# A change to a kernel

A Trainium2 kernel in raw Bass. Each change is traced through the code before it is run; then its result is given, and at the end why.

## The inputs

From the reference program:

~~~python
D_MODEL = 1024
BATCH = 1
SEQ = 1024
DEPTH = 2
DEC_BATCH = 8
DEC_SEQ = 8
PAST_LEN = 1024
PAGE_SIZE = 128
HEAD_DIM = 64
NSA_HEADS = 8
NSA_KV_HEADS = 2
NSA_GROUP = NSA_HEADS // NSA_KV_HEADS
NSA_WIDTH = NSA_HEADS * HEAD_DIM
KV_WIDTH = NSA_KV_HEADS * HEAD_DIM
NSA_COLS = NSA_WIDTH + 6 * KV_WIDTH + 3 * NSA_HEADS
RWKV_HEADS = 8
RWKV_WIDTH = RWKV_HEADS * HEAD_DIM
MIX_WIDTH = NSA_WIDTH + RWKV_WIDTH
DECAY_LORA = 64
ICLR_LORA = 64
GATE_LORA = 128
RW_COLS = 3 * RWKV_WIDTH + DECAY_LORA + ICLR_LORA + GATE_LORA
RW_SPLITS = (RWKV_WIDTH, RWKV_WIDTH + DECAY_LORA, 2 * RWKV_WIDTH + DECAY_LORA,
             3 * RWKV_WIDTH + DECAY_LORA, 3 * RWKV_WIDTH + DECAY_LORA + ICLR_LORA)
IN_COLS = NSA_COLS + RW_COLS
CMP_BLOCK = 32
CMP_STRIDE = 16
CMP_HIDDEN = 256
SEL_BLOCK = 64
SEL_TOPK = 8
N_LOCAL_BLOCKS = 2
WINDOW = 256
QUERY_BLOCK = 128
D_FF = 2752
CONV_WIDTH = 3
ROPE_THETA = 10000.0
NORM_EPS = 1e-6
GN_EPS = 64e-5
NEG_BIG = -1e30
~~~

The reference program's inputs, by name, type and shape:

~~~text
x_prompt: float32 [1, 1024, 1024]
x_sample: float32 [8, 8, 1024]
cache_kv: float32 [2, 80, 128, 4, 2, 64]
page_table: int32 [8, 8]
state_win: float32 [2, 8, 256, 2, 2, 64]
state_wkv: float32 [2, 8, 8, 64, 64]
state_shift: float32 [2, 8, 1792]
state_conv: float32 [2, 8, 2, 2752]
norm_mix: float32 [2, 1024]
w_in: float32 [2, 1024, 3096]
cmp_pe: float32 [2, 2, 32, 64]
cmp_w1: float32 [2, 2, 2048, 256]
cmp_w2: float32 [2, 2, 256, 64]
rw_mu: float32 [2, 1792]
rw_w0: float32 [2, 512]
rw_w_b: float32 [2, 64, 512]
rw_a0: float32 [2, 512]
rw_a_b: float32 [2, 64, 512]
rw_g_b: float32 [2, 128, 512]
rw_k_k: float32 [2, 512]
rw_k_a: float32 [2, 512]
rw_r_k: float32 [2, 8, 64]
rw_gn_w: float32 [2, 512]
rw_gn_b: float32 [2, 512]
w_out: float32 [2, 1024, 1024]
norm_ffn: float32 [2, 1024]
ffn_w_gate: float32 [2, 1024, 2752]
ffn_w_up: float32 [2, 1024, 2752]
ffn_conv_w: float32 [2, 3, 2752]
ffn_conv_b: float32 [2, 2752]
ffn_w_down: float32 [2, 2752, 1024]
norm_final: float32 [1024]
~~~

## The kernel

This version passes the check below. Parts that the changes do not touch are left out, as marked.

~~~python
from contextlib import ExitStack, contextmanager
import itertools
import math
import numpy as np
import concourse.bass as bass
from concourse import mybir
F32 = mybir.dt.float32
F32R = mybir.dt.float32r
I32 = mybir.dt.int32
ALU = mybir.AluOpType
ACT = mybir.ActivationFunctionType
AX = mybir.AxisListType
P = 128
# ... lines 14 to 23 left out
HD = 64
# ... lines 25 to 33 left out
SCALE = HD ** -0.5
NEG = -1e30
GROUPS = [(0, 384), (384, 384), (768, 320)]
BANK = 512
E05 = math.exp(-0.5)
_W = [("ident", P), ("ones", P), ("blk", P), ("gmask", P), ("gmask_s", P), ("lev", 6 * CH),
# ... lines 40 to 47 left out
def constants():
    c = np.zeros((P, CW), np.float32)
    def put(name, a):
        o, w = CO[name]
        a = np.asarray(a, np.float32).reshape(a.shape[0], -1)
        c[:a.shape[0], o:o + w] = a
    p = np.arange(P)
    put("ident", np.eye(P))
    put("ones", np.ones((P, P)))
    put("blk", p[:, None] // 64 == p[None, :] // 64)
# ... lines 58 to 120 left out
    for n, after in zip(nums, nums[1:] + [None]):
# ... lines 122 to 132 left out
_NUMBER = itertools.count()
class Scope(ExitStack):
# ... lines 135 to 137 left out
    def sb(self, name, shape, dt=F32, side=None):
        return self.enter_context(self.nc.sbuf_tensor(f"{name}_{next(_NUMBER)}", shape, dt, side=side))
    def place(self, base, tiles):
        out = []
        for name, shape in tiles:
            out.append(self.nc.alloc_sbuf_tensor_at(f"{name}_{next(_NUMBER)}", shape, F32, offset=base))
            base += math.prod(shape[1:]) * 4
        return out
    def shared(self, tiles):
        size = max(math.prod(shape[1:]) * 4 for _, shape, _ in tiles)
        self.sb("shared", [P, size // 4], F32, "right")
        return [self.nc.alloc_sbuf_tensor_at(f"{name}_{next(_NUMBER)}", shape, dt, offset=self.nc.sbuf_top) for name, shape, dt in tiles]
def ds(start, size):
    return bass.ds(start, size)
def bc(ap, n):
    return ap.unsqueeze(len(ap.shape)).to_broadcast([*ap.shape, n])
def mid(ap, n):
    return ap.unsqueeze(1).to_broadcast([ap.shape[0], n, ap.shape[1]])
def f32(ap):
    return ap.bitcast(F32)
CHUNK = 2
# ... lines 159 to 161 left out
UNITS = [(hp, g) for g in range(3) for hp in range(4)]
FEATURE_STEPS = 4 * len(UNITS)
AHEAD = 4
def alternate(nsa, features):
    done = 0
    for i in range(1, NSA_STEPS + 1):
        next(nsa)
        while done < FEATURE_STEPS and done * (NSA_STEPS - AHEAD) < FEATURE_STEPS * i:
            next(features)
            done += 1
    assert next(nsa, "end") == "end" and next(features, "end") == "end"
def projections(nc, ps, cst, cbuf, ptab, carried, l, first, first_in, qT, ksT, kwT, vs, vw, gate, wend, kcz, vcz, A, O, X):
    nf = len(F_ORDER)
    names = ("x_in0 x_in1 x_in2 x_in3 x_in4 g_in const_in in_misc w_in0 w_in1 w_in2 w_hi w_ready x_hi x_split squared acc_done summed sums_read rooted rs_ready rs9_ready rs9_scaled products "
             "raw_copied scaled edges mixed0 mixed raw_read sent0 sent1 shift_kept tanned "
             "n_done n_copied n_turned n_kept ta_done rotated gates_made kv_kept0 kv_kept1 kv_kept2 "
             "rk_in0 rk_in1 z_done gates_ready picked sq_ready sq_done spread cum_ready prev_ready decays ak_ready guarded kr_rooted recip_ready k_ready "
             "kkn_ready kka_ready out_ready pool_out f_kept rk_kept vec1 seed")
    with Scope(nc) as sc, stage(nc, names) as (
            block, x_in0, x_in1, x_in2, x_in3, x_in4, g_in, const_in, in_misc, w_in0, w_in1, w_in2, w_hi, w_ready, x_hi, x_split, squared, acc_done, summed, sums_read, rooted, rs_ready, rs9_ready, rs9_scaled, products,
            raw_copied, scaled, edges, mixed0, mixed, raw_read, sent0, sent1, shift_kept, tanned,
            n_done, n_copied, n_turned, n_kept, ta_done, rotated, gates_made, kv_kept0, kv_kept1, kv_kept2,
            rk_in0, rk_in1, z_done, gates_ready, picked, sq_ready, sq_done, spread, cum_ready, prev_ready, decays, ak_ready, guarded, kr_rooted, recip_ready, k_ready,
# ... lines 185 to 190 stand in the diff
        wl = sc.sb("pr_wl", [P, 2, KD * 280], F32R)
        work = sc.sb("pr_work", [P, 4 * NT])
        raw = work[:, 0:2 * NT].rearrange("p (u t) -> p u t", u=2)
        xm = work[:, 2 * NT:4 * NT].rearrange("p (u t) -> p u t", u=2)
        sq = raw
        rsm = sc.sb("pr_rsm", [P, 2, NB, NQ + 1])
        rs9 = sc.sb("pr_rs9", [P, TT])
# ... lines 198 to 203 left out
        vec = sc.sb("pr_vec", [P, 4, 4])
        vk = sc.sb("pr_vk", [P, 4])
        restart = sc.sb("pr_restart", [P, 448])
        cs = sc.sb("pr_cs", [P, TT, 64])
        kvt = sc.sb("pr_kvt", [P, 3, 256])
        tb = sc.sb("pr_tb", [P, 4, P])
# ... lines 210 to 226 stand in the diff
            i, k, kt = pieces[j]
            if i < nf:
                return w_raw[:, j % 3, :].rearrange("p (k m) -> p k m", k=KD)
            w = NSA_GROUPS[i - nf][1]
            return w_raw[:, j % 3, 0:2 * w].rearrange("p (k m) -> p k m", k=2)
        def weights(tile, i):
# ... lines 233 to 245 left out
        def load_unit(sp, n):
            hp, grp = UNITS[n]
            o, w = GROUPS[grp]
            for i, f in enumerate((hp, hp + 4)):
                sp.dma_start(f_in[:, n % 2, i, 0:w], X["xmT"][f, :, o:o + w]).then_inc(rk_in[n % 2], 16)
        def store_unit(sp, n):
            hp, grp = UNITS[n]
# ... lines 253 to 255 left out
            sp.dma_start(X["rk"][hp, :, o:o + w], f_rk[:, 0:w]).then_inc(rk_kept, 16)
            sp.wait_ge(out_ready, n + 1)
            sp.dma_start(X["arbk"][c:c + w // CH, :, hp].rearrange("c p n -> p c n"), f_out[:, 0:w // CH].rearrange("p c a t -> p c (a t)")).then_inc(f_kept, 16)
# ... lines 259 to 262 left out
        def nsa_sync(sp):
            for s in range(NSA_STEPS):
# ... lines 265 to 268 left out
                if 0 <= d < len(NSA_GROUPS) * TT:
                    n, t = divmod(d, TT)
                    m = tokens(t)
                    rows = slice(t * P, t * P + m)
                    if n < 3:
                        sp.wait_ge(rotated, 2 * d + 2)
                        dst = O["kvrows"][l, rows, 256 * n:256 * n + 256] if n < 2 else X["winr"][rows, :]
# ... lines 276 to 282 left out
        def features_sync(sp):
            for n, (hp, grp) in enumerate(UNITS):
# ... lines 285 to 299 left out
        def _(sp):
# ... lines 301 to 356 left out
        def _(pool):
            def split_piece(j):
# ... lines 359 to 368 left out
                for c in range(kt // CHUNK):
                    k, kr = slice(k0 + c * CHUNK, k0 + (c + 1) * CHUNK), slice(c * CHUNK, (c + 1) * CHUNK)
                    pool.tensor_copy(hi[:, k, :], src[:, kr, :]).then_inc(w_hi, 1)
                    pool.wait_ge(w_hi, chunk0[j] + c + 1)
                    pool.tensor_tensor(lo[:, k, :], src[:, kr, :], f32(hi[:, k, :]), ALU.subtract).then_inc(w_ready, 1)
# ... lines 374 to 379 left out
            def features_pool():
                for n, (hp, grp) in enumerate(UNITS):
# ... lines 382 to 398 left out
        def nsa_tensor(pe):
            def turn(d):
# ... lines 401 to 408 left out
                for i in range(1 if n < 3 else 2):
                    mm = pe.transpose(ps[:, b + i * P:b + i * P + m], kvt[0:m, d % 3, i * P:(i + 1) * P], cst["ident"][0:m, 0:m])
# ... lines 411 to 427 left out
        def features_tensor(pe):
            for n, (hp, grp) in enumerate(UNITS):
# ... lines 430 to 434 left out
                    pe.wait_ge(gates_ready, 2 * n)
                for half in range(2):
                    m = pe.matmul(ps[:, (5 + half) * BANK:(5 + half) * BANK + w], lora[64 * half:64 * half + 64, hp * P:(hp + 1) * P],
                                  wa[64 * half:64 * half + 64, o:o + w], start=True, stop=True)
                m.then_inc(z_done, 1)
                yield
                yield
# ... lines 442 to 452 stand in the diff
        def _(pe):
            def rows_of(i, k):
                high, low = weights(wh, i), weights(wl, i)
                bank = 3 * (i % 2)
                for j, (w, x) in enumerate(((high, xh), (high, xl), (low, xh))):
                    for b, (o, cols) in enumerate(GROUPS):
                        m = pe.matmul(ps[:, (bank + b) * BANK:(bank + b) * BANK + cols], w[:, k, :], x[:, k, o:o + cols],
# ... lines 460 to 473 left out
            for b, (o, w) in zip(sum_banks, GROUPS):
                pe.matmul(ps[:, b * BANK:b * BANK + w], cst["ones"], rs[:, o:o + w], start=True, stop=True)
            for t in range(TT):
                w = tokens(t)
                m = pe.matmul(ps[0:w, 6 * BANK + 400 + t:6 * BANK + 401 + t], rs[:, t * P:t * P + w], cst["ones"][:, 0:1], start=True, stop=True)
            m.then_inc(summed, 1)
            for i in range(2 if l == 0 else 0, nf):
# ... lines 481 to 484 left out
                if i - 3 in K_TILES:
                    q = K_TILES.index(i - 3)
                    pe.wait_ge(picked, 2)
                    pe.wait_ge(sq_ready, q + 1)
                    for g, at in enumerate(SPANS):
                        m = pe.matmul(ps[32 * g:32 * g + 32, 7 * BANK:7 * BANK + 384], pick[:, 6 - 2 * q:38 - 2 * q], sqk[:, at:at + 384], start=(q == 0), stop=(q == 3))
# ... lines 491 to 536 left out
        def features_scalar(act):
            for n, (hp, grp) in enumerate(UNITS):
# ... lines 539 to 551 left out
                act.activation(f_sw[:, 0:w], ps[:, 5 * BANK:5 * BANK + w], ACT.Sigmoid, bias=vec[:, 0, hp:hp + 1]).then_inc(gates_ready, 1)
                act.activation(a, ps[:, 6 * BANK:6 * BANK + w], ACT.Sigmoid, bias=vec[:, 1, hp:hp + 1]).then_inc(gates_ready, 1)
# ... lines 554 to 566 left out
        def _(act):
# ... lines 568 to 582 left out
            for i in range(nf):
# ... lines 584 to 601 left out
                if i == nf - 3:
                    act.wait_ge(guarded, 1)
                    act.activation(kr[0:96, :], kr[0:96, :], ACT.Sqrt).then_inc(kr_rooted, 1)
# ... lines 605 to 608 left out
        def nsa_vector(dve):
            for s in range(NSA_STEPS):
                if s < len(NSA_GROUPS) * TT:
# ... lines 612 to 614 left out
                    x = kvt[0:m, s % 3, 0:heads * HD].rearrange("p (h e d) -> p h e d", h=heads, e=2)
# ... lines 616 to 625 left out
                    dve.tensor_tensor(x1, ta, tc, ALU.subtract).then_inc(rotated, 1)
                    dve.tensor_tensor(x2, td, te, ALU.add).then_inc(rotated, 1)
                yield
        def features_vector(dve):
            def removals(n):
                hp, grp = UNITS[n]
# ... lines 632 to 635 left out
                if grp < 2:
                    dve.tensor_copy(wend[:, hp, 6 * grp:6 * grp + 6], f_w[:, CH - 1:w:CH])
                else:
                    dve.tensor_copy(wend[:, hp, 12:NCH], f_w[:, CH - 1:256:CH])
                    dve.tensor_copy(wend[:, hp, NCH:NCH + NB], f_w[:, 256 + NQ - 1:w:NQ])
                dve.wait_ge(kka_ready, n + 1)
                for e in range(2):
                    hf = slice(64 * e, 64 * e + 64)
                    m = dve.tensor_tensor(f_out[hf, 0:c, 2 + e, :], parts(f_kk[n % 2])[hf], parts(f_wi)[hf], ALU.mult)
                m.then_inc(out_ready, 1)
            for n, (hp, grp) in enumerate(UNITS):
# ... lines 647 to 659 left out
                dve.tensor_tensor(f_sw[:, 0:w], f_cum[:, 0:w], f_sw[:, 0:w], ALU.subtract).then_inc(prev_ready, 1)
# ... lines 661 to 664 left out
                dve.tensor_scalar(f_k2[:, 0:w], a, vec[:, 3, hp:hp + 1], vk[:, hp:hp + 1], ALU.mult, ALU.add).then_inc(ak_ready, 1)
# ... lines 666 to 670 left out
                dve.wait_ge(spread, n + 1)
                dve.scalar_tensor_tensor(out=kk, in0=k_in, scalar=vec[:, 2, hp:hp + 1], in1=ps[:, 7 * BANK:7 * BANK + w], op0=ALU.mult, op1=ALU.mult).then_inc(kkn_ready, 1)
# ... lines 673 to 675 left out
                for e in range(2):
                    hf = slice(64 * e, 64 * e + 64)
# ... lines 678 to 685 left out
        def _(dve):
            dve.memset(rs9[:, :], 1.0).then_inc(rs9_scaled, 1)
            dve.memset(pick[:, :], 0.0).then_inc(picked, 1)
            if l == 0:
                dve.wait_ge(g_in, 16)
                for k in range(KD):
                    dve.wait_ge(x_hi, k + 1)
                    dve.scalar_tensor_tensor(out=xl[:, k, :], in0=xr[k % 5], scalar=g[:, k:k + 1], in1=f32(xh[:, k, :]), op0=ALU.mult, op1=ALU.subtract).then_inc(x_split, 1)
# ... lines 694 to 701 left out
            dve.wait_ge(rs9_scaled, 1)
            dve.tensor_scalar(rs9[:, 0:TT - 1], ps[:, 6 * BANK + 400:6 * BANK + 400 + TT - 1], 1.0 / D, 1e-6, ALU.mult, ALU.add)
            dve.tensor_scalar(rs9[0:NS, TT - 1:TT], ps[0:NS, 6 * BANK + 400 + TT - 1:6 * BANK + 400 + TT], 1.0 / D, 1e-6, ALU.mult, ALU.add)
            for b, (o, w) in zip(sum_banks, GROUPS):
                m = dve.tensor_scalar(rs[:, o:o + w], ps[:, b * BANK:b * BANK + w], 1.0 / D, 1e-6, ALU.mult, ALU.add)
            m.then_inc(sums_read, 1)
            dve.memset(raw[:, :, 0:1], 0.0)
# ... lines 709 to 715 stand in the diff
            dve.reciprocal(rs9[:, :], rs9[:, :]).then_inc(rs9_ready, 1)
            dve.reciprocal(rs[:, :], rs[:, :]).then_inc(rs_ready, 1)
            dve.wait_ge(rs_ready, 1)
            for i, f in enumerate(F_ORDER):
                u = i % 2
                to = wa[:, :] if i == 0 else xm[:, u, :]
                dve.wait_ge(raw_copied, i + 1)
# ... lines 723 to 734 left out
                dve.tensor_tensor(to[:, 0:SEQ], raw[:, u, 0:SEQ], raw[:, u, 1:SEQ + 1], ALU.subtract)
                dve.tensor_tensor(xs, rsm[:, u, :, 0:NQ], rq, ALU.subtract).then_inc(mixed0, 1)
# ... lines 737 to 739 left out
                dve.scalar_tensor_tensor(out=xs, in0=xs, scalar=mu[:, f:f + 1], in1=rq, op0=ALU.mult, op1=ALU.add).then_inc(mixed, 1)
                dve.wait_ge(mixed, i + 1)
                dve.sem_inc(raw_read, 1)
                if i == nf - 4:
                    dve.wait_ge(sq_done, 4)
                    dve.tensor_scalar(kr[0:96, :], ps[0:96, 7 * BANK:7 * BANK + U], 1e-24, None, ALU.max).then_inc(guarded, 1)
# ... lines 746 to 755 stand in the diff
SCAN_STEPS = 19 * PAIRS
SAMPLE_STEPS = 4 + 16 * NB + 9
LEAD = 10
ROWS_IN = 16 * (PAGES + 3)
def turns(scan, sample, chunk):
    done = 0
    for i in range(1, SCAN_STEPS + 1):
        if i <= LEAD:
            next(chunk)
        next(scan)
        while done * (SCAN_STEPS - LEAD) < SAMPLE_STEPS * (i - LEAD):
            next(sample)
            done += 1
    assert next(scan, "end") == "end" and next(sample, "end") == "end" and next(chunk, "end") == "end"
def scan_with_samples(nc, ps, cst, l, first, first_in, early, early_in, rows_early_in, scan_kept, wend, kcz, vcz, qT, gate, ptab, A, O, X):
    HALF = (slice(0, 64), slice(64, 128))
    OTHER = (slice(64, 128), slice(0, 64))
# ... lines 773 to 785 left out
    with Scope(nc) as sc, stage(nc, f"{scan_names} {sample_names} {chunk_names}") as (block, *sems):
# ... lines 787 to 801 left out
        base = nc.sbuf_base
        region = sc.sb("sc_region", [P, 13600])
        kvp2, kvc, kt, ksT, wT = sc.place(base, (("sa_kvp", [P, 2, 4, 1024]), ("sa_kvc", [P, 4, 4, P]), ("sa_kt", [P, 4, 8, 64]), ("sa_ksT", [P, 2, 512]), ("sa_wT", [P, 272])))
        (_, _, eG, eAT, eCT, eXX, eys, ep1, ebkr, eUV, eGV, eyo, eAM, eS8, emasks) = sc.place(base, (
            ("sc_arbk_at", [P, 4, 4, CH]), ("sc_vT_at", [P, 4, CH]), ("sc_G", [P, 2, 4, P]), ("sc_AT", [P, 4, CH]), ("sc_CT", [P, LEVELS, 4, CH]),
            ("sc_XX", [P, 2, 4, CH]), ("sc_ys", [P, 4, CH]), ("sc_p1", [P, 4, 64]), ("sc_bkr", [P, 4, P]), ("sc_UV", [P, 2, 4, 64]), ("sc_GV", [P, 2, 4, 64]),
            ("sc_yo", [P, 4, 64]), ("sc_AM", [P, 2, 4, NB, CH]), ("sc_S8", [P, 4, NB, 64]), ("sc_masks", [P, sum(w for _, w in parts)])))
# ... lines 809 to 814 left out
        egmask, seqt, seqp = (eoff[name] for name, _ in parts)
        w1 = sc.sb("cp_w1", [P, 2, 16, 256])
        w2 = sc.sb("cp_w2", [P, 2, 2, HD])
# ... lines 818 to 840 left out
        vc = sc.sb("sa_vc", [64, 2, HD])
# ... lines 842 to 855 left out
        o2 = sc.sb("sa_o", [64, 2, HD])
# ... lines 857 to 899 left out
        def chunk_tensor(pe):
# ... lines 901 to 907 left out
            for h in range(4):
                pe.transpose(ps[:, BC + h * P:BC + (h + 1) * P], earbk[:, h, 2:4, :].rearrange("p a t -> p (a t)"), cst["ident"])
            for h in range(4):
                for e in range(2):
                    o = BD + e * 256 + h * 64
                    m = pe.matmul(ps[OTHER[e], o:o + 64], evT[:, h, :], cst["ident"][:, 64 * e:64 * e + 64], start=True, stop=True)
# ... lines 914 to 1022 left out
        def chunk_vector(dve):
# ... lines 1024 to 1067 left out
            for h, b in enumerate((BA, BD, BC, BB)):
# ... lines 1069 to 1071 left out
                dve.tensor_tensor(eS8[:, h], eS8[:, h], bc(wend[:, h, NCH:NCH + NB], 64), ALU.mult).then_inc(e_s_ready, 1)
# ... lines 1073 to 1098 left out
        def scan_tensor(pe):
            pe.wait_ge(zeroed, 1)
            for p in range(PAIRS):
                u = p % 2
                for s in range(2):
# ... lines 1104 to 1124 left out
                    for h in range(4):
                        pe.transpose(ps[:, tb + h * P:tb + (h + 1) * P], arbk[:, u, s, h, 2:4, :].rearrange("p a t -> p (a t)"), cst["ident"])
                    for h in range(4):
                        for e in range(2):
                            o = vb + e * 256 + h * 64
                            m = pe.matmul(ps[OTHER[e], o:o + 64], vT[:, u, s, h, :], cst["ident"][:, 64 * e:64 * e + 64], start=True, stop=True)
# ... lines 1131 to 1338 left out
        def sample_tensor(pe):
# ... lines 1340 to 1342 left out
            for c in range(NB + 1):
                u = c % 2
                kvp, wk, kn, wn = kvp2[:, u], wk2[:, u], kn2[:, u], wn2[:, u]
                for i in range(2):
# ... lines 1347 to 1354 left out
                    for kg in (2 * i, 2 * i + 1):
                        for n in range(4):
                            o = (4 + kg) * BANK + n * P
                            m = pe.transpose(ps[:, o:o + P], kvc[:, n, kg, :], cst["ident"])
                    m.then_inc(k_turned, 1)
                    yield
                for kv in range(2):
                    for half in range(2):
                        b = (4 + 2 * kv + half) * BANK
                        for part in range(2):
# ... lines 1365 to 1372 left out
                            if c == 0 and kv == 0 and half == 0 and part == 0:
                                pe.wait_ge(weighed, 32)
                                for n in range(4):
                                    m = pe.matmul(ps[:, BD + n:BD + n + 1], wsum[:, n * P:(n + 1) * P], cst["ones"][:, 0:1], start=True, stop=True)
# ... lines 1377 to 1379 left out
                if c < NB:
                    pe.wait_ge(row_in[u], ROWS_IN * (c // 2 + 1))
                    for e in range(2):
                        pe.wait_ge(hid_ready, 4 * c + e + 1)
                        for n in range(4):
                            o = (4 + e) * BANK + n * P
                            m = pe.transpose(ps[:, o:o + P], kvp[:, n, e * 512 + 256:e * 512 + 384], cst["ident"])
                        m.then_inc(sel_turned, 1)
                    pe.wait_ge(hid_ready, 4 * c + 3)
                    for n in range(2):
                        pe.transpose(ps[:, BC + n * P:BC + (n + 1) * P], wk[:, n, 0:P], cst["ident"])
                    pe.transpose(ps[:, BC + 256:BC + 264], wn[:, 0:P], cst["ident"][0:8, 0:8])
                    pe.transpose(ps[:, BC + 264:BC + 272], kn[:, 0:P], cst["ident"][0:8, 0:8]).then_inc(win_turned, 1)
# ... lines 1393 to 1426 left out
                pe.transpose(ps[0:64, BC + 320:BC + 384], pg[:, 1:65], cst["ident"][0:64, 0:64])
                for n in range(2):
                    pe.transpose(ps[:, BC + n * 64:BC + n * 64 + 64], sw[:, n * P:(n + 1) * P], cst["ident"][0:64, 0:64])
                pe.transpose(ps[0:8, BC + 128:BC + 192], sw[:, 256:264], cst["ident"][0:64, 0:64]).then_inc(p_turned, 1)
# ... lines 1431 to 1437 left out
                for n in range(2):
                    for g in range(2):
                        pe.matmul(oo[g], pwT[:, n, 32 * g:32 * g + 32], wk[:, n, P + g * HD:P + (g + 1) * HD], start=(n == 0), stop=False)
                for g in range(2):
                    m = pe.matmul(oo[g], pwT[0:8, 2, 32 * g:32 * g + 32], wn[:, P + g * HD:P + (g + 1) * HD], start=False, stop=True)
# ... lines 1443 to 1447 left out
                for n in range(8):
                    pe.transpose(ps[:, BA + n * 64:BA + n * 64 + 64], s_[:, n * P:(n + 1) * P], cst["ident"][0:64, 0:64])
                pe.transpose(ps[0:8, BB:BB + 64], s_[:, 1024:1032], cst["ident"][0:64, 0:64]).then_inc(s_turned, 1)
# ... lines 1451 to 1453 left out
                for n in range(8):
                    e, pp = n // 4, n % 4
                    for g in range(2):
                        pe.matmul(oo[g], pT[:, n, 32 * g:32 * g + 32], kvp[:, pp, e * 512 + 384 + g * HD:e * 512 + 384 + (g + 1) * HD], start=(n == 0), stop=False)
                for g in range(2):
                    m = pe.matmul(oo[g], pT[0:8, 8, 32 * g:32 * g + 32], kn[:, P + g * HD:P + (g + 1) * HD], start=False, stop=True)
# ... lines 1460 to 1533 left out
        def sample_vector(dve):
            step = Chain(dve, chain_sem)
            dve.memset(pg[:, :], 0.0)
            dve.memset(kcz[:, :], 0.0)
            dve.memset(vcz[:, :], 0.0)
# ... lines 1539 to 1546 left out
            step(dve.tensor_reduce(gsel[:, :, :].rearrange("p b c -> p (b c)"), gv, AX.X, ALU.add))
            yield
            for c in range(NB + 1):
# ... lines 1550 to 1567 left out
                if c == NB:
                    for g in range(2):
                        hf = slice(64 * g, 64 * g + 64)
                        dve.tensor_copy(kcz[hf, hf], ps[hf, BD:BD + 64])
                        dve.tensor_copy(vcz[hf, hf], ps[hf, BD + 64:BD + 128]).then_inc(kc_kept, 1)
# ... lines 1573 to 1578 left out
                step(dve.tensor_reduce(st[:, 0:1], ps[0:64, BD + 256:BD + 319], AX.X, ALU.max))
# ... lines 1580 to 1592 left out
                step(dve.tensor_reduce(im[:, :], pg[:, 1:69].rearrange("p (s c) -> p s c", c=4), AX.X, ALU.add))
# ... lines 1594 to 1606 left out
                for e in range(2):
                    dve.tensor_tensor_reduce(out=s_[:, e * 512:(e + 1) * 512].rearrange("p (s t) -> p s t", s=16),
                                             in0=ps[0:64, (4 + e) * BANK:(5 + e) * BANK].rearrange("p (s t) -> p s t", s=16),
                                             in1=bc(sel[:, 0, 0:16], 32), scale=-SCALE, scalar=3e38, op0=ALU.add, op1=ALU.min, accum_out=st[:, 8 + e:9 + e])
                step(dve.tensor_tensor_reduce(out=s_[:, 1024:1032], in0=s_[:, 1024:1032], in1=sel[:, 0, 16:17].to_broadcast([64, 8]), scale=-SCALE,
                                              scalar=3e38, op0=ALU.add, op1=ALU.min, accum_out=st[:, 10:11]))
                dve.tensor_reduce(st[:, 12:13], st[:, 8:11], AX.X, ALU.min).then_inc(s_masked, 1)
# ... lines 1614 to 1657 left out
        def _(sp):
# ... lines 1659 to 1699 left out
        def _(pe):
            turns(scan_tensor(pe), sample_tensor(pe), chunk_tensor(pe))
        @block.scalar
        def _(act):
            turns(scan_scalar(act), sample_scalar(act), chunk_scalar(act))
        @block.vector
        def _(dve):
            turns(scan_vector(dve), sample_vector(dve), chunk_vector(dve))
        @block.gpsimd
        def _(pool):
            turns(scan_pool(pool), sample_pool(pool), chunk_pool(pool))
FPART = 8
class WeightRing:
# ... lines 1713 to 1719 left out
    def borrow(self, tiles):
        out, o = [], self.base
        for name, shape in tiles:
            out.append(self.nc.alloc_sbuf_tensor_at(f"{name}_{next(_NUMBER)}", shape, F32, offset=o))
            o += math.prod(shape[1:]) * 4
        assert o <= self.base + 4 * KD * P * 4
        return out
FF_ORDER = (*range(FF - 2), FF - 1, FF - 2)
# ... lines 1728 to 1743 left out
def load_weights(sp, ring, l, j, A):
    kind, n, f0, kt = dense_products()[j]
    if kind == "both":
        for c, w in ((0, A["w_gate"]), (HD, A["w_up"])):
            sp.dma_start(ring.raw[:, j % ring.RAW, :, c:c + HD], w[l, n, :, :, 0:HD]).then_inc(ring.w_in[j % ring.RAW], 16)
# ... lines 1749 to 1755 left out
    elif f0 + kt == FF:
        for half in range(2):
            sp.dma_start(ring.raw[HD * half:HD * half + HD, j % ring.RAW, kt - 1, :], A["w_down"][l, n, 0:HD, FF - 1, :]).then_inc(ring.w_in[j % ring.RAW], 16)
# ... lines 1759 to 1782 left out
def blend(attention, compressed, output, first=False):
    done_c = done_o = 0
    for i in range(ATTENTION_STEPS):
        if first:
            next(attention)
            assert not 1 <= i <= len(ITEMS) or done_c >= 7 * (T_ORDER.index(ITEMS[i - 1][0]) + 1) or ITEMS[i - 1][2]
        for _ in range(2 if i < 6 else 1):
            if done_c < COMPRESSED_STEPS:
                next(compressed)
                done_c += 1
        while done_o * (ATTENTION_STEPS - 6 - OUTPUT_FROM) < OUTPUT_STEPS * min(i + 1 - OUTPUT_FROM, ATTENTION_STEPS - 6 - OUTPUT_FROM):
            next(output)
            done_o += 1
        if not first:
            next(attention)
        if 0 <= i < len(ITEMS):
            assert done_c >= 7 * (T_ORDER.index(ITEMS[i][0]) + 1) or ITEMS[i][2]
    assert next(attention, "end") == "end" and next(compressed, "end") == "end" and next(output, "end") == "end"
def prompt_mixing(nc, ps, cst, l, early, early_in, rows_early_in, scan_kept, home, ring, mixT, kcz, vcz, qT, ksT, kwT, vs, vw, gate, A, X):
# ... lines 1802 to 1806 left out
    with Scope(nc) as sc, stage(nc, f"{attention_names} {compressed_names} {output_names}") as (block, *sems):
# ... lines 1808 to 1825 left out
        sc.sb("cm_apart", [P, (home + EARLY_AT - nc.sbuf_base) // 32 * 8])
        assert nc.sbuf_base == home + EARLY_AT
# ... lines 1828 to 1854 left out
        def attention_sync(sp):
            for _ in range(ATTENTION_STEPS):
                yield
        def attention_tensor(pe):
            def scores(i):
# ... lines 1860 to 1865 left out
                for g in range(2):
                    b, hf = score_bank(i, g), slice(64 * g, 64 * g + 64)
# ... lines 1868 to 1876 left out
            def transposes(i):
                n = ITEMS[i][4]
                for g in range(2):
# ... lines 1880 to 1883 left out
                    for a in range(n):
                        m = pe.transpose(ps[:, b + a * P:b + (a + 1) * P], s[:, i % LAG, g, a * P:(a + 1) * P], cst["ident"])
                    m.then_inc(turned, 1)
            def values(i):
# ... lines 1888 to 1890 left out
                if br and r == 0:
# ... lines 1892 to 1894 left out
                    pe.matmul(ps[:, OUTB:OUTB + BANK], vcz[:, :], ptc[:, k, :], start=True, stop=False)
# ... lines 1896 to 1938 left out
        def attention_vector(dve):
            step = Chain(dve, chain_a)
            def mask(i):
# ... lines 1942 to 1947 left out
                for g in range(2):
# ... lines 1949 to 1956 left out
                    else:
                        dve.tensor_tensor_reduce(out=x.rearrange("p (s d) -> p s d", d=64), in0=ps[:, b:b + w].rearrange("p (s d) -> p s d", d=64),
                                                 in1=bc(selm[:, t, g, 2 * a:2 * (a + n)], 64), scale=-SCALE, scalar=3e38,
# ... lines 1960 to 1990 left out
        def compressed_sync(sp):
            for _ in range(COMPRESSED_STEPS):
                yield
        def compressed_tensor(pe):
            for k, t in enumerate(T_ORDER):
                if k:
                    pe.wait_ge(ptc_kept, k)
                for r in range(R4):
                    m = pe.matmul(ps[:, CB + r * P:CB + (r + 1) * P], qT[:, r, t * P:(t + 1) * P], kcz[:, :], start=True, stop=True)
# ... lines 2000 to 2003 left out
                for r in range(R4):
                    m = pe.transpose(ps[:, CB + r * P:CB + (r + 1) * P], cg[:, r * P:(r + 1) * P], cst["ident"])
# ... lines 2006 to 2021 left out
        def compressed_vector(dve):
            step = Chain(dve, chain_c)
            dve.memset(pgb[:, :, :], 0.0).then_inc(padded, 1)
            for k, t in enumerate(T_ORDER):
                yield
                if k == 0:
                    dve.wait_ge(early_in, early_count)
                    dve.tensor_copy(identr[:, :], cst["ident"]).then_inc(causal_ready, 1)
# ... lines 2030 to 2035 left out
                dve.tensor_reduce(m8[:, 0, :], heads(cs), AX.X, ALU.max).then_inc(c_max, 1)
# ... lines 2037 to 2039 left out
                step(dve.tensor_reduce(m8[:, 1, :], heads(cs), AX.X, ALU.add))
# ... lines 2041 to 2043 left out
                dve.tensor_tensor(heads(cs), heads(cs), bc(m8[:, 1, :], 64), ALU.mult).then_inc(p_ready, 1)
                yield
                dve.wait_ge(p_ready, k + 1)
                step(dve.tensor_reduce(pgb[:, :, 1:65], cs[:, :].rearrange("p (r g c) -> p g c r", r=R4, g=2), AX.X, ALU.add))
                step(dve.tensor_reduce(im[:, :, :], pgb[:, :, 1:65].rearrange("p g (s c) -> p g s c", c=4), AX.X, ALU.add))
                step(dve.tensor_tensor(im[:, :, :], im[:, :, :], pgb[:, :, 0:61:4], ALU.add))
                step(dve.tensor_tensor(im[:, :, :], im[:, :, :], mid(K["keep"][:, t * 16:(t + 1) * 16], 2), ALU.mult))
                step(dve.tensor_tensor(im[:, :, :], im[:, :, :], mid(K["add"][:, t * 16:(t + 1) * 16], 2), ALU.add))
# ... lines 2052 to 2061 left out
        def compressed_pool(pool):
            for k, t in enumerate(T_ORDER):
                yield
                pool.wait_ge(c_max, k + 1)
                pool.tensor_tensor(heads(cs), heads(cs), bc(m8[:, 0, :], 64), ALU.subtract).then_inc(c_sub, 1)
# ... lines 2067 to 2071 left out
                pool.tensor_tensor(heads(cg), heads(cs), bc(gate[:, t * 24:t * 24 + 8], 64), ALU.mult).then_inc(gated, 1)
# ... lines 2073 to 2091 left out
        def output_tensor(pe):
            for i in range(TT + 2 + 3):
                if i < TT:
# ... lines 2095 to 2097 left out
                    for hp in range(4):
                        m = pe.matmul(ps[0:n, OB + 8 * i:OB + 8 * i + 8], rk[:, hp, i * P:i * P + n], rk8[:, hp, :], start=(hp == 0), stop=(hp == 3))
# ... lines 2100 to 2102 left out
            for j in range(TT):
# ... lines 2104 to 2114 left out
                for hp in range(4):
                    m = pe.transpose(ps[:, OB + hp * P:OB + hp * P + n], o[0:n, hp * P:(hp + 1) * P], cst["ident"][0:n, 0:n])
# ... lines 2117 to 2120 left out
            for r in range(R4):
                m = pe.transpose(ps[:, OB + r * NS:OB + (r + 1) * NS], os_[:, r * P:(r + 1) * P], cst["ident"][0:NS, 0:NS])
# ... lines 2123 to 2157 left out
        def output_vector(dve):
            step = Chain(dve, chain_o)
            def scale(j):
                n = tokens(j)
                dve.tensor_tensor(heads(y[0:n, j, :]), heads(y[0:n, j, :]), bc(var[0:n, j, :], HD), ALU.mult).then_inc(scaled_y, 1)
            step(dve.memset(var[:, :, :], 1.0))
            for i in range(TT + 2):
                if i < TT:
                    n = tokens(i)
                    dve.wait_ge(y_in[i], 16)
                    step(dve.tensor_reduce(mean[0:n, i, :], heads(y[0:n, i, :]), AX.X, ALU.add))
                    dve.tensor_scalar(mean[0:n, i, :], mean[0:n, i, :], 1.0 / HD, None, ALU.mult).then_inc(mean_ready, 1)
                if 0 <= i - 2:
# ... lines 2171 to 2173 left out
                    dve.tensor_reduce(var[0:n, j, :], heads(sq[0:n, j % 2, :]), AX.X, ALU.add).then_inc(summed_y, 1)
                yield
            dve.wait_ge(summed_y, TT)
            dve.tensor_scalar(var[:, :, :], var[:, :, :], 1.0 / HD, 64e-5, ALU.mult, ALU.add).then_inc(var_ready, 1)
# ... lines 2178 to 2198 left out
        def output_pool(pool):
            step = Chain(pool, chain_p)
            def weigh(j, part):
# ... lines 2202 to 2215 left out
                step(pool.tensor_tensor(heads(vj), heads(vj), bc(bonus[0:n, j, :], HD), ALU.mult))
            for i in range(TT + 2):
                if i < TT:
                    n = tokens(i)
                    pool.wait_ge(mean_ready, i + 1)
                    pool.tensor_tensor(heads(y[0:n, i, :]), heads(y[0:n, i, :]), bc(mean[0:n, i, :], HD), ALU.subtract).then_inc(centred, 1)
# ... lines 2222 to 2235 left out
        def _(sp):
# ... lines 2237 to 2254 left out
        def _(pe):
            blend(attention_tensor(pe), compressed_tensor(pe), output_tensor(pe), first=True)
        @block.scalar
        def _(act):
            blend(attention_scalar(act), compressed_scalar(act), output_scalar(act), first=True)
        @block.vector
        def _(dve):
            blend(attention_vector(dve), compressed_vector(dve), output_vector(dve), first=True)
        @block.gpsimd
        def _(pool):
            blend(attention_pool(pool), compressed_pool(pool), output_pool(pool), first=True)
def dense_layer(nc, ps, cst, l, ring, mixT, mixl, home, carried, A, O, X):
# ... lines 2267 to 2273 left out
    with Scope(nc) as sc, stage(
            nc, "x_in0 x_in1 stored0 stored1 g_in conv_in sent w_hi w_ready products taken mix_hi mix_split added x_hi x_split squared acc_done summed sums_read "
                "rooted rs_ready gate_scaled edges conv0 conv1 conv_done silu_done weighed h_done h_hi h_split zeroed normed spread copied third_added third_squared third_summed gained", ring.w_in) as (
            block, x_in0, x_in1, stored0, stored1, g_in, conv_in, sent, w_hi, w_ready, products, taken, mix_hi, mix_split, added, x_hi, x_split, squared, acc_done, summed, sums_read,
            rooted, rs_ready, gate_scaled, edges, conv0, conv1, conv_done, silu_done, weighed, h_done, h_hi, h_split, zeroed, normed, spread, copied, third_added, third_squared, third_summed, gained):
# ... lines 2279 to 2287 left out
        before = sc.sb("de_before", [P, FF, NB, 2])
        co = sc.sb("de_co", [P, FF, NB + 1, 2])
        r9 = sc.sb("de_r9", [P, 16])[:, 0:TT]
        sc.sb("de_apart", [P, (home - nc.sbuf_base) // 32 * 8])
        assert nc.sbuf_base == home
# ... lines 2293 to 2299 left out
        def _(sp):
# ... lines 2301 to 2343 left out
        def _(pool):
            for j, (kind, n, f0, kt) in enumerate(jobs):
# ... lines 2346 to 2349 left out
                for i in range(kt // CHUNK):
                    k = slice(i * CHUNK, (i + 1) * CHUNK)
                    pool.tensor_copy(hi[:, k, :], raw[:, k, :]).then_inc(w_hi, 1)
                    pool.wait_ge(w_hi, chunks[j] + i + 1)
                    pool.tensor_tensor(lo[:, k, :], raw[:, k, :], f32(hi[:, k, :]), ALU.subtract).then_inc(w_ready, 1)
        @block.tensor
        def _(pe):
            def sums():
                for i, (o, w) in enumerate(GROUPS):
                    b = (5 + i) * BANK
                    m = pe.matmul(ps[:, b:b + w], cst["ones"], rs[:, o:o + w], start=True, stop=True)
# ... lines 2361 to 2388 left out
            if last:
                for t in range(TT):
# ... lines 2391 to 2393 left out
                    m = pe.matmul(ps[0:w, 7 * BANK + 400 + t:7 * BANK + 401 + t], rs[:, t * P:t * P + w], cst["ones"][:, 0:1], start=True, stop=True)
                m.then_inc(summed, 1)
                pe.wait_ge(rs_ready, 2)
                for t in range(TT):
                    w = min(P, NT - t * P)
                    o = (5 + t // 3) * BANK + t % 3 * P
                    m = pe.transpose(ps[:, o:o + w], r9[0:w, t:t + 1].to_broadcast([w, P]), cst["ident"][0:w, 0:w])
                m.then_inc(spread, 1)
        @block.scalar
        def _(act):
# ... lines 2404 to 2406 left out
            for j, (kind, n, f0, kt) in enumerate(jobs):
# ... lines 2408 to 2416 left out
                elif kind == "down" and f0 == closing:
# ... lines 2418 to 2442 left out
                    if last and n == KD - 1:
                        act.wait_ge(sums_read, 2)
                        act.activation(r9[:, :], r9[:, :], ACT.Sqrt).then_inc(rooted, 1)
                        act.wait_ge(spread, 1)
                        act.copy(rs[:, 384:768], ps[:, 6 * BANK:6 * BANK + 384])
                        act.copy(rs[:, 768:NT], ps[:, 7 * BANK:7 * BANK + 320]).then_inc(copied, 1)
                elif kind in ("up", "both"):
                    rows, q = slice(0, HD if kind == "both" else P), FF_ORDER.index(n)
                    act.wait_ge(conv_done, q + 1)
                    act.activation(c[rows, :], c[rows, :], ACT.Silu).then_inc(silu_done, 1)
# ... lines 2453 to 2455 left out
                    act.copy(hh[rows, n - f0, :], h[rows, :]).then_inc(h_hi, 1)
        @block.vector
        def _(dve):
            def square(n, done, x, gain):
                if x is not None:
                    dve.wait_ge(x_hi, done + n + 1)
                    dve.scalar_tensor_tensor(out=xl[:, n, :], in0=x, scalar=gain[:, n:n + 1], in1=f32(xh[:, n, :]), op0=ALU.mult, op1=ALU.subtract).then_inc(x_split, 1)
# ... lines 2463 to 2478 left out
            dve.memset(co[HD:P, FF - 1, :, :], 0.0)
            dve.memset(ge[:, 0:2], 0.0).then_inc(zeroed, 1)
            dve.memset(r9[:, :], 1.0).then_inc(zeroed, 1)
            for k in range(KD):
                dve.wait_ge(mix_hi, k + 1)
                dve.tensor_tensor(mixl[:, k, :], mixT[:, k, :], f32(mixh[:, k, :]), ALU.subtract).then_inc(mix_split, 1)
# ... lines 2485 to 2487 left out
            for j, (kind, n, f0, kt) in enumerate(jobs):
                bank = 3 * (j % 2)
                if kind in ("out", "down"):
# ... lines 2491 to 2512 left out
                    elif shut:
# ... lines 2514 to 2520 left out
                        if thirds:
# ... lines 2522 to 2527 left out
                            dve.wait_ge(spread, 1)
# ... lines 2529 to 2533 left out
                if kind in ("gate", "both"):
                    pr, q = slice(0, HD if kind == "both" else P), FF_ORDER.index(n)
# ... lines 2536 to 2562 left out
                if kind in ("up", "both"):
                    pr, up = (slice(0, HD), slice(HD, P)) if kind == "both" else (slice(0, P), slice(0, P))
# ... lines 2565 to 2572 left out
                    dve.tensor_tensor(low, h[pr, :], f32(hh[pr, n - f0, :]), ALU.subtract).then_inc(h_split, 1)
# ... lines 2574 to 2577 left out
def ahead_of_mixing(nc, home):
    out, base = [], home + EARLY_AT
    for name, shape in (("cm_const", [P, MIX_WIDTH]), ("ro_rk", [P, 4, NT]), ("ro_ga", [P, NT]), ("ro_rk8", [P, 4, 8])):
        out.append(nc.alloc_sbuf_tensor_at(name, shape, F32, offset=base))
        base += math.prod(shape[1:]) * 4
    assert base <= home + EARLY_AT + 8192 * 4
    return out
def ahead_of_scan(nc, home):
    arbk = nc.alloc_sbuf_tensor_at("sc_arbk", [P, 4, 4, CH], F32, offset=home)
    vT = nc.alloc_sbuf_tensor_at("sc_vT", [P, 4, CH], F32, offset=home + 16 * CH * 4)
# ... lines 2588 to 2593 left out
def between_layers(nc, home):
    size = KD * NT * 4
    xh, xl = (nc.alloc_sbuf_tensor_at(n, [P, KD, NT], F32R, offset=home + i * size) for i, n in enumerate(("xh", "xl")))
    return xh, xl, nc.alloc_sbuf_tensor_at("rs", [P, NT], F32, offset=home + 2 * size)
def trunk(nc, A, O, X):
    with ExitStack() as top:
        pst = top.enter_context(nc.psum_tensor("ps", [P, 8 * BANK], F32))
        ps = pst[:, :]
        cbuf = top.enter_context(nc.sbuf_tensor("cbuf", [P, 3 * P], F32))
        ptab = top.enter_context(nc.sbuf_tensor("ptab", [1, NB * PAGES], I32))
        cst = {n: cbuf[:, i * P:(i + 1) * P] for i, n in enumerate(("ident", "ones", "blk"))}
        early_in, rows_early_in, scan_kept, first_in = (top.enter_context(nc.semaphore(n)) for n in ("early_in", "rows_early_in", "scan_kept", "first_in"))
        for l in range(L):
            with Scope(nc) as mixed:
# ... lines 2608 to 2612 left out
                kcz = mixed.sb("kcz", [P, P])
                vcz = mixed.sb("vcz", [P, P])
# ... lines 2615 to 2687 left out
    X = {n: nc.dram_tensor(f"scr_{n}", s, F32, kind="Internal").ap() for n, s in SCRATCH.items()}
# ... lines 2689 to 2709 left out
~~~

## The check

Each version is built for the chip and then run in the instruction-level simulator with its race detector on. The run must end, and the outputs must be finite and agree with the reference within bounds. A version can fail by a data race, a semaphore race, a deadlock, NaN or inf, wrong values, a read of memory that it has not written, or a refusal by the build. The simulator fills memory that was never written with NaN and refuses most reads of bytes that still belong to an earlier tile.

## Change 1, to the kernel above

~~~diff
--- before.py
+++ after.py
@@ -185,6 +185,9 @@
             kkn_ready, kka_ready, out_ready, pool_out, f_kept, rk_kept, vec1, seed):
         x_in, w_in, sent, kv_kept, rk_in = (x_in0, x_in1, x_in2, x_in3, x_in4), (w_in0, w_in1, w_in2), (sent0, sent1), (kv_kept0, kv_kept1, kv_kept2), (rk_in0, rk_in1)
         xh, xl, rs = carried
+        bottom = nc.sbuf_base
+        def reduced_at(name, shape, at):
+            return nc.alloc_sbuf_tensor_at(f"{name}_{next(_NUMBER)}", shape, F32R, offset=at)
         sc.sb("pr_carried", [P, CARRIED])
         w_raw = sc.sb("pr_raw", [P, 3, KD * P])
         wh = sc.sb("pr_wh", [P, 2, KD * 280], F32R)
@@ -210,17 +213,23 @@
         U = 384
         f_sw, f_cum, f_w, f_wi, f_pw, f_a0, f_a1, f_kk0, f_kk1, f_rk = (work[:, n * U:(n + 1) * U] for n in range(10))
         f_a, f_kk = (f_a0, f_a1), (f_kk0, f_kk1)
+        k2_at = nc.sbuf_base
         f_k2 = sc.sb("pr_k2", [P, U])
         kr = sc.sb("pr_kr", [P, U])
         pick = f_k2[:, 0:38]
-        wide23 = sc.sb("pr_wide", [P, 2 * P])
-        wide = (kcz[:, :], vcz[:, :], wide23[:, 0:P], wide23[:, P:2 * P])
+        wide23 = sc.sb("pr_wide", [P, 2 * P], F32R)
+        wide01 = reduced_at("pr_wide01", [P, 2 * P], bottom - 2 * P * 4)
+        wide = (wide01[:, 0:P], wide01[:, P:2 * P], wide23[:, 0:P], wide23[:, P:2 * P])
+        heads_at = sc.sb("pr_heads", [P, 8])
+        lower = sc.sb("pr_lower", [P, 1])
+        kr_hi, kr_two = reduced_at("pr_kr_hi", [P, U], k2_at), reduced_at("pr_kr_two", [P, U], k2_at + U * 4)
         f_in = sc.sb("pr_in", [P, 2, 2, U])
         f_out = sc.sb("pr_out", [P, 6, 4, CH])
         sqk = f_out[:, :, :, :].rearrange("p c a t -> p (c a t)")[:, 0:NT]
         xr = (xm[:, 0, :], xm[:, 1, :], wa[:, :], sqk, f_in[:, :, :, :].rearrange("p u i t -> p (u i t)")[:, 0:NT])
         K_TILES = [F_ORDER.index(hp + 4) for hp in range(4)]
         SPANS = (0, 384, NT - 384)
+        SPAN_ROWS = (0, 32, 64)
         pieces = [(i, 0, KD) for i in range(nf)] + [(nf + n, k, 2) for n in range(len(NSA_GROUPS)) for k in range(0, KD, 2)]
         chunk0 = [KD // CHUNK * i for i in range(nf)] + [KD // CHUNK * nf + n for n in range(len(pieces) - nf + 1)]
         def raw_piece(j):
@@ -442,11 +451,11 @@
                 if n:
                     pe.wait_ge(kkn_ready, n)
                 else:
-                    pe.wait_ge(picked, 6)
-                    pe.wait_ge(recip_ready, 1)
+                    pe.wait_ge(picked, 7)
+                    pe.wait_ge(recip_ready, 3)
                 at, c0 = 32 * grp, o - SPANS[grp]
-                pe.matmul(ps[:, 7 * BANK:7 * BANK + w], wide[hp][at:at + 8, :],
-                          kr[at:at + 8, c0:c0 + w], start=True, stop=True).then_inc(spread, 1)
+                pe.matmul(ps[:, 7 * BANK:7 * BANK + w], wide[hp][at:at + 16, :],
+                          kr_two[at:at + 16, c0:c0 + w], start=True, stop=True).then_inc(spread, 1)
                 yield
                 yield
         @block.tensor
@@ -709,7 +718,13 @@
             if l == 0:
                 dve.wait_ge(const_in, 32)
             dve.wait_ge(picked, 1)
+            dve.tensor_copy(pick[:, 14:16], cst["blk"][:, 63:65])
             dve.tensor_copy(pick[:, 6:8], cst["blk"][:, 63:65]).then_inc(picked, 1)
+            for at in SPAN_ROWS:
+                rows, own, next8 = slice(at, at + 16), slice(at, at + 8), slice(at + 8, at + 16)
+                dve.tensor_reduce(lower[rows, :], cst["ident"][rows, next8], AX.X, ALU.add)
+                m = dve.scalar_tensor_tensor(out=heads_at[rows, :], in0=cst["ident"][rows, own], scalar=-1.0, in1=cst["ident"][rows, next8], op0=ALU.mult, op1=ALU.subtract)
+            m.then_inc(picked, 1)
             dve.wait_ge(in_misc, 96)
             dve.tensor_scalar(vk[:, :], vec[:, 3, :], -1.0, 1.0, ALU.mult, ALU.add).then_inc(vec1, 1)
             dve.wait_ge(rooted, 1)
@@ -746,10 +761,16 @@
                 if i == nf - 2:
                     dve.wait_ge(kr_rooted, 1)
                     dve.reciprocal(kr[0:96, :], kr[0:96, :]).then_inc(recip_ready, 1)
+                    dve.wait_ge(recip_ready, 1)
+                    dve.tensor_copy(kr_hi[0:96, :], kr[0:96, :]).then_inc(recip_ready, 1)
+                    dve.wait_ge(recip_ready, 2)
+                    dve.scalar_tensor_tensor(out=kr_two[0:96, :], in0=f32(kr_hi[0:96, :]), scalar=lower[0:96, :], in1=kr[0:96, :], op0=ALU.mult, op1=ALU.subtract).then_inc(recip_ready, 1)
                 if 3 <= i < 7:
-                    for at in (0, 32, 64):
+                    if i == 3:
+                        dve.wait_ge(picked, 3)
+                    for at in SPAN_ROWS:
                         hp = i - 3
-                        m = dve.tensor_copy(wide[hp][at:at + 8, :].rearrange("p (h c) -> p h c", c=HD), bc(cst["ident"][at:at + 8, at + 2 * hp:at + 2 * hp + 2], HD))
+                        m = dve.tensor_copy(wide[hp][at:at + 16, :].rearrange("p (h c) -> p h c", c=HD), bc(heads_at[at:at + 16, 2 * hp:2 * hp + 2], HD))
                     m.then_inc(picked, 1)
             alternate(nsa_vector(dve), features_vector(dve))
 PAIRS = NCH // 2
~~~

### Trace

1. Hunks in order.
- Hunk 1: `bottom = nc.sbuf_base` and helper `reduced_at`, which places an F32R tensor at a given byte offset.
- Hunk 2: `k2_at` is saved. `wide23` becomes F32R. `wide01` [P,256] F32R is placed at `bottom - 1024` in place of `kcz` and `vcz`. New tiles are `heads_at` [P,8] and `lower` [P,1]. `kr_hi` sits at `k2_at` and `kr_two` at `k2_at + 1536`. `SPAN_ROWS` is added.
- Hunk 3: the tensor engine waits for `picked` 7 and `recip_ready` 3. The spread matmul contracts 16 rows of F32R `wide` with `kr_two` into bank 7.
- Hunk 4: an extra copy goes to `pick[:, 14:16]`. `lower` and `heads_at` are built for rows 0:16, 32:48 and 64:80, with one more `picked` increment.
- Hunk 5: after the reciprocal, `kr_hi` and `kr_two` are computed over rows 0:96. The `wide` copies cover 16 rows and read `heads_at`.

2. Pick algebra. `pick[:, 6 - 2 * q:38 - 2 * q]` has 32 columns. For q=0, columns 6,7 give output rows 0,1 and columns 14,15 give rows 8,9. For q=3 the slice is 0:32, giving rows 6,7 and 14,15. Rows 0..7 therefore hold the eight head sums and rows 8..15 repeat them. Rows 16..31 of each span get zeros from the memset columns, so `kr[0:96]` is wholly written by `dve.tensor_scalar(kr[0:96, :], ps[0:96, ...], 1e-24, None, ALU.max)`. The 38-column width holds 14:16.

3. Signs. In rows `at..at+7`, the reduction of `cst["ident"][rows, next8]` is 0, so `kr_two = 0*hi - kr`, which rounds to -hi. In rows `at+8..at+15` it is 1, giving `hi - kr = -lo`. `heads_at` is -1 at (at+j, j) and at (at+8+j, j). The product is hi + lo for head j, and `2 * hp:2 * hp + 2` broadcast by 64 picks the pair. The values are right in the rows the matmul reads.

4. Semaphore `picked`: memset 1, pick copy 2, last `heads_at` instruction 3, then four `wide` builds at i=3..6, total 7. The tensor wait of 7 matches, and the vector wait of 3 at i=3 comes after all three were issued. The tensor wait of 2 for `pick` is met by the second copy; the copy to 14:16 is issued before it on the same FIFO queue. Does that FIFO guarantee the earlier write landed? The Trainium skill's VectorE page says a following op starts after the pipe empties unless it is not held, and warns only of stale same-engine reads. The passing source often signals on the last of several writes. Both copies are tiny and `pick` is consumed only after `sq_ready`, which needs later work. No fault is visible here.

5. Semaphore `recip_ready`: reciprocal 1, `kr_hi` 2, `kr_two` 3, with vector waits of 1 and 2 between them. The tensor wait of 3 is met at the i = nf-2 trip. No cycle appears.

6. Aliases. `f_k2` is 384*4 = 1536 bytes, a multiple of 32, so `k2_at + U * 4` is the base of `kr`. `kr_two` is `kr` in place, element by element, with the same start and step. `kr_hi` covers `f_k2`, thus `pick`. Are pick's readers finished? `guarded` follows `dve.wait_ge(sq_done, 4)`, and `kr_hi` follows `kr_rooted`, which follows `guarded`. The last `pick` matmul is presumably what `sq_done` reports; its increment is in omitted lines. The first feature write to `f_k2` comes later on the same vector queue.

7. `wide01` occupies the last 1024 bytes below `bottom`. Two [P,128] F32 tiles are exactly 1024 bytes, so this is `kcz` and `vcz` if nothing was allocated after `vcz`. The lines after that allocation are left out, so this rests on no printed evidence either way.

8. Operand legality. All partition starts are 0, 32 or 64, and both matmul operands are F32R with 16 rows. The `scalar_tensor_tensor` calls take SBUF inputs starting in the same quadrant. `lower` is F32, so its reduction is not low precision. Growth is about 64 bytes.

9. Who writes `lower`? Only `dve.tensor_reduce(lower[rows, :], ...)` with `rows = slice(at, at + 16)` for at = 0, 32, 64. Written rows: 0..15, 32..47, 64..79. The reader is `scalar=lower[0:96, :]`, which takes rows 16..31, 48..63 and 80..95 too. No memset of `lower` exists; its name is new, so the diff shows every use. `sc.sb("pr_lower", [P, 1])` is its own allocation.

10. Could an earlier stage have filled those bytes? For l=0, projections is the first stage that the printed trunk suggests; inside it `pr_lower` is a separate allocation. Those 48 rows therefore hold the NaN fill. `f32(kr_hi) * NaN - kr` writes NaN to `kr_two` rows 16..31, 48..63 and 80..95.

11. Does it reach an output? The matmul reads `kr_two[at:at + 16]` only, so the NaN stays out of the results. The read itself still happens. The surrounding code takes care of this case: `rs9` gets `memset(..., 1.0)` before a partial column is filled, and the 32-column `pick` fills all 96 rows of `kr`. `lower` has no such fill. `heads_at` is also partly written, but `heads_at[at:at + 16, ...]` reads only written rows.

12. Weighing. The arithmetic and counts hold. The one certain fault on every schedule is the vector instruction reading 48 never-written partitions of `lower` in layer 0. It is a read of unwritten memory, with NaN on the way as the nearby label. The forecast is that the simulator stops at that instruction.

Verdict before the run: it reads memory that it has not written, or goes out of bounds (chance of passing: 10 in 100).

### Result

The version read memory that it had not written, or went out of bounds.

~~~text
RuntimeError: Attempt to read data for sbuf tensor pr_lower_33 (id: 50) accessed memory that's partially uninitialized
~~~

## Trying a fix

Step 9 of the trace found this fault. The message's `pr_lower_33` is the `lower` tile, and "partially uninitialized" fits its 48 rows that no reduce fills. A repair can give `lower[0:96, :]` finite values first; one fill before the reduces keeps the single 96-row `kr_two` instruction.

~~~diff
--- before.py
+++ after.py
@@ -695,4 +695,5 @@
         def _(dve):
             dve.memset(rs9[:, :], 1.0).then_inc(rs9_scaled, 1)
+            dve.memset(lower[:, :], 0.0)
             dve.memset(pick[:, :], 0.0).then_inc(picked, 1)
             if l == 0:
~~~

The memset fills `lower`, so `scalar=lower[0:96, :]` reads only written rows; the gaps become 0 * hi - kr, which is finite. Its overlap with the reduces rests on the existing wait for `picked` 1, raised by the next vector instruction, so no count moves. Left-over risks are a demand for the memset's own increment, and a hidden fault in the `wide01` placement or the F32R matmul, neither of which has run yet. Chance of passing: 80 in 100.

The patched version passed the check.

The run confirms that filling `lower` cures the read; it was not run on a chip. The patch adds one vector instruction, and the change stays whole. By the printed readers it changes no value that a result uses; what it removes is the read of unwritten rows. The cause's "its 48 rows that no reduce fills" is too few: of 128 partitions, 80 are unfilled, and 48 of those are read. "neither of which has run yet" fails for `wide01`: its copies at i = 3 and 4 likely precede the failing read at i = nf - 2.

## Why change 1 failed

The deciding rule is the checker's: a vector instruction may read only written bytes, whether or not its result is used later. Before the change there was no `lower`. The 96-row instructions on `kr` then read rows that the 32-column `pick` matmuls and the `ALU.max` instruction had wholly filled.

On a chip the stale scalars would spoil only `kr_two` rows 16..31, 48..63 and 80..95. The Trainium skill's VectorE page says each partition lane is an independent pipeline, and the spread matmul reads only `kr_two[at:at + 16, ...]`. By the code, only the checker objects; a chip run of the failing version was not run.

The trace in hindsight. The trace's forecast was right. Step 9 decided it by setting the written rows of `lower` against the `lower[0:96, :]` read, and step 11 correctly showed that the unwritten rows do not reach the matmul. The totals of steps 4 and 5, `picked` 7 and `recip_ready` 3, hold on a recount.

Step 7 left the placement of `wide01` below `bottom` open, and step 6 rested on an omitted `sq_done` increment. Step 4 closed the ordering of the two `pick` copies softly. The patched version keeps all three unchanged, so the simulator accepts them; that settles nothing about the chip. No second fault showed.

To carry over. When a tile is filled in parts and then read by one instruction over a wider range, list the written partitions and columns against the whole range read, even where the extra results are never used.
